# A change to a kernel

A Trainium2 kernel in raw Bass. Each change is traced through the code before it is run; then its result is given, and at the end why.

## The inputs

From the reference program:

~~~python
D_MODEL = 1024
BATCH = 1
SEQ = 256
DEPTH = 2
GRID_W = 64
HEAD_DIM = 64
EPS = 1e-6
ROPE_THETA = 10000.0
Q_BLOCK = 128
NEG_INF = -1e30
NA_HEADS = 4
NA_WIN_ROWS = 8
NA_WIN_COLS = 16
GQA_Q_HEADS = 6
GQA_KV_HEADS = 2
DIL_GROUPS = ((128, 1), (512, 4), (2048, 16))
DIL_HEADS_PER_GROUP = 2
DIL_HEADS = len(DIL_GROUPS) * DIL_HEADS_PER_GROUP
QA_W = NA_HEADS * HEAD_DIM
QB_W = GQA_Q_HEADS * HEAD_DIM
QC_W = DIL_HEADS * HEAD_DIM
KA_W = NA_HEADS * HEAD_DIM
KB_W = GQA_KV_HEADS * HEAD_DIM
KC_W = DIL_HEADS * HEAD_DIM
Q_W = QA_W + QB_W + QC_W
KV_W = KA_W + KB_W + KC_W
N_BRANCHES = 3
GATE_W = N_BRANCHES * D_MODEL
IN_W = Q_W + 2 * KV_W + GATE_W
BR_A = NA_HEADS * HEAD_DIM
BR_B = GQA_Q_HEADS * HEAD_DIM
BR_C = DIL_HEADS_PER_GROUP * HEAD_DIM
BRANCH_W = BR_A + BR_B + BR_C
FFN_DIM = 2816
N_EXPERTS = 8
TOP_K = 2
EXPERT_DIM = 3584
kernel_name = 'hybrid_gated_mixer_encoder'
_drawn_inputs = setup_inputs
def setup_inputs(seed: int = 0) -> dict:
    key = jax.random.key(seed)
    ks = jax.random.split(key, 12)
    n_dense = (DEPTH + 1) // 2
    n_moe = DEPTH // 2
    f32 = jnp.float32
    nrm = jax.random.normal
    x = nrm(ks[0], (BATCH, SEQ, D_MODEL), f32)
    norm_gains = 1.0 + 0.1 * nrm(ks[1], (DEPTH, 2, D_MODEL), f32)
    w_in = nrm(ks[2], (DEPTH, D_MODEL, IN_W), f32) * D_MODEL ** -0.5
    qk_gains = 1.0 + 0.1 * nrm(ks[3], (DEPTH, 3, 2, HEAD_DIM), f32)
    na_rpb = 0.1 * nrm(ks[4], (DEPTH, NA_HEADS, 2 * NA_WIN_ROWS - 1, 2 * NA_WIN_COLS - 1), f32)
    branch_scale = jnp.concatenate([
        jnp.full((BR_A,), BR_A ** -0.5, f32),
        jnp.full((BR_B,), BR_B ** -0.5, f32),
        jnp.full((BR_C,), BR_C ** -0.5, f32)])
    w_branch = nrm(ks[5], (DEPTH, BRANCH_W, D_MODEL), f32) * branch_scale[None, :, None]
    w_out = nrm(ks[6], (DEPTH, D_MODEL, D_MODEL), f32) * D_MODEL ** -0.5
    ffn_w_gu = nrm(ks[7], (n_dense, D_MODEL, 2 * FFN_DIM), f32) * D_MODEL ** -0.5
    ffn_w_down = nrm(ks[8], (n_dense, FFN_DIM, D_MODEL), f32) * FFN_DIM ** -0.5
    moe_router = nrm(ks[9], (n_moe, D_MODEL, N_EXPERTS), f32) * D_MODEL ** -0.5
    moe_w_gu = nrm(ks[10], (n_moe, N_EXPERTS, D_MODEL, 2 * EXPERT_DIM), f32) * D_MODEL ** -0.5
    moe_w_down = nrm(ks[11], (n_moe, N_EXPERTS, EXPERT_DIM, D_MODEL), f32) * EXPERT_DIM ** -0.5
    return {'x': x, 'norm_gains': norm_gains, 'w_in': w_in, 'qk_gains': qk_gains,
            'na_rpb': na_rpb, 'w_branch': w_branch, 'w_out': w_out,
            'ffn_w_gu': ffn_w_gu, 'ffn_w_down': ffn_w_down, 'moe_router': moe_router,
            'moe_w_gu': moe_w_gu, 'moe_w_down': moe_w_down}
def setup_inputs(seed=0):
    import zlib
    import numpy as np
    out = dict(_drawn_inputs(seed))
    spreads = {}
    factors = {}
    for name, (base, spread) in spreads.items():
        noise = np.random.default_rng([zlib.crc32(name.encode()), seed]).standard_normal(out[name].shape)
        drawn = base * np.exp(spread * noise) if base else spread * noise
        out[name] = __import__('jax').numpy.asarray(drawn.astype(out[name].dtype))
    for name, factor in factors.items():
        out[name] = (out[name] * factor).astype(out[name].dtype)
    return out
~~~

## The kernel

This version passes the check below. Parts that the changes do not touch are left out, as marked.

~~~python
from contextlib import ExitStack
import numpy as np
import concourse.bass as bass
from concourse import mybir
F32 = mybir.dt.float32
F32R = mybir.dt.float32r
I32 = mybir.dt.int32
ALU = mybir.AluOpType
ACT = mybir.ActivationFunctionType
AX_X = mybir.AxisListType.X
P = 128
SEQ, D_MODEL, DEPTH = 256, 1024, 2
BLOCKS = SEQ // P
DC = D_MODEL // P
# ... lines 15 to 18 left out
SCALE = HEAD ** -0.5
# ... lines 20 to 37 left out
EXPERTS, EXPERT_DIM = 8, 3584
SLOTS = 96
# ... lines 40 to 51 left out
TOKENS = 32
TOKEN_GROUPS = SLOTS // TOKENS
# ... lines 54 to 57 left out
STREAMS = 4
PARTS = 2
Y_STREAM = D_MODEL // STREAMS
STREAM = (COLS, EXPERT_DIM // STREAMS - COLS)
ACT_COL = (0, STREAM[0])
CHUNKS = [STREAMS * width // P for width in STREAM]
# ... lines 64 to 77 stand in the diff
C_ROPE = C_COLM + GRID_W
C_ZERO = C_ROPE + 2 * 2 * BLOCKS * HEAD
C_END = C_ZERO + D_MODEL
ROWS = SLOTS
NO_ROW = EXPERTS * ROWS
NO_Y = NO_ROW - ROWS
def softmax_units():
    v0 = 0
# ... lines 86 to 102 left out
DUOS = [(v, g) for v in range(NV) for g in range(len(UNITS[2 * v][0]))]
# ... lines 104 to 118 left out
    for layer in range(DEPTH):
        tiles += [("qkv", layer, n) for n in range(QKV_TILES)]
        tiles += [("gate", layer, n) for n in range(GATE_TILES)]
# ... lines 122 to 137 left out
DOWN = down_tiles()
# ... lines 139 to 142 left out
    for part in range(PARTS):
        for kind in "gu":
# ... lines 145 to 153 left out
def build(nc, x_in, norm_gains, w_in, qk_gains, na_rpb, w_branch, w_out, ffn_w_gu, ffn_w_down,
# ... lines 155 to 165 left out
    with ExitStack() as ctx:
        def sb(name, cols, dt=F32, scope=ctx):
            return scope.enter_context(nc.sbuf_tensor(name, [P, cols], dt))
# ... lines 169 to 172 left out
        def sem(name):
            return ctx.enter_context(nc.semaphore(name))
        bank = [ctx.enter_context(nc.psum_tensor(f"bank{i}", [P, 512], F32)) for i in range(8)]
# ... lines 176 to 178 left out
        (b_raw, b_hi), (b2_raw, b_lo) = sb_split("b", DC * SEQ), sb_split("b2", DC * SEQ)
        x_sb = sb("x_sb", BLOCKS * D_MODEL)
        h_sb = sb("h_sb", BLOCKS * D_MODEL)
        cst = sb("cst", C_BAND)
        qk_gain = sb("qk_gain", 6 * HEAD)
# ... lines 184 to 190 stand in the diff
        head_ss = sb("head_ss", BLOCKS * QK_HEADS)
        head_rstd = sb("head_rstd", BLOCKS * QK_HEADS)
        neg_max = sb("neg_max", NU * BLOCKS)
        exp_sum = sb("exp_sum", NU * BLOCKS)
# ... lines 195 to 214 left out
        late = sb("late", D_MODEL)
# ... lines 216 to 227 left out
        hT = [pair(a_hi, a_lo, DC * SEQ, SEQ), pair(b_hi, b_lo, DC * SEQ, SEQ)]
# ... lines 229 to 232 left out
        pickedT = a_raw[:, D_MODEL:D_MODEL + DC * SLOTS].rearrange("p (c t) -> p c t", t=SLOTS)
# ... lines 234 to 246 left out
        rope_a, rope_b = prob_area, probT_rope[:, 0:6 * SEQ]
        probT = probT_rope[:, 0:8 * SEQ].rearrange("p (s e c t) -> p s e c t", s=2, e=2, c=2)
# ... lines 249 to 255 stand in the diff
        esum = exp_sum[:, :].rearrange("p (u b) -> p u b", b=BLOCKS)
        rsum = exp_rsum[:, :].rearrange("p (u b) -> p u b", b=BLOCKS)
        ident = cst[:, C_IDENT:C_IDENT + P]
# ... lines 259 to 265 stand in the diff
        mod16 = attn_cst[:, C_MOD16 - C_BAND:C_COLM - C_BAND]
        colmask = attn_cst[:, C_COLM - C_BAND:C_ROPE - C_BAND]
        rope_cs = attn_cst[:, C_ROPE - C_BAND:C_ZERO - C_BAND].rearrange("p (r s b d) -> p r s b d", r=2, s=2, b=BLOCKS)
        ffn_act = [score_area[:, i * 512:(i + 1) * 512] for i in range(2)]
        at = [TOKEN_GROUPS * STREAM[0]]
# ... lines 271 to 283 stand in the diff
        row_at = rows_f[:, two * EXPERTS:(two + BLOCKS) * EXPERTS].rearrange("p (b e) -> p b e", b=BLOCKS)
        row_f = rows_f[:, (two + BLOCKS) * EXPERTS:]
        pairs = sorting[:, 0:EXPERTS * EXPERTS].rearrange("p (a b) -> p a b", b=EXPERTS)
        count, key, order, lowest, highest, position, cap, margin, is_last = [
# ... lines 288 to 291 left out
            "p (k b) -> p k b", k=2)
# ... lines 293 to 300 stand in the diff
        lo_ready = sem("lo_ready")
        w_used = sem("w_used")
        gainT_done, gainT_ready = sem("gainT_done"), sem("gainT_ready")
        sumsq_done, rstd_ready = sem("sumsq_done"), sem("rstd_ready")
        h_ready, xT_done = sem("h_ready"), sem("xT_done")
        hT_hi_ready, hT_ready = sem("hT_hi_ready"), sem("hT_ready")
# ... lines 307 to 318 left out
        sigmoid_done, y_done, y_read = sem("sigmoid_done"), sem("y_done"), sem("y_read")
# ... lines 320 to 330 stand in the diff
        rows_zeroed, ranks_ready, dispatched, picked_loaded = (
            sem("rows_zeroed"), sem("ranks_ready"), sem("dispatched"), sem("picked_loaded"))
# ... lines 333 to 336 left out
        dve_step = sem("dve_step")
        pool_step = sem("pool_step")
        expert_rank = sem("expert_rank")
# ... lines 340 to 419 left out
        def passes(eng, first_picks, body, next_round=None):
# ... lines 421 to 430 left out
            if OVER:
                eng.wait_ge(most_ready, 1)
                count = eng.value_load(most[0:1, 0:1], min_val=0, max_val=2 * SEQ)
# ... lines 434 to 439 left out
        def _(sp):
# ... lines 441 to 475 left out
            def load_tile(j, e):
# ... lines 477 to 484 left out
                part, first, n = DOWN[t]
# ... lines 486 to 535 left out
            if OVER:
                sp.wait_ge(most_ready, 1)
                count = sp.value_load(most[0:1, 0:1], min_val=0, max_val=2 * SEQ)
# ... lines 539 to 546 left out
        def _(pool):
            steps = [0]
            def own(ins):
                steps[0] += 1
                ins.then_inc(pool_step, 1)
                pool.wait_ge(pool_step, steps[0])
# ... lines 553 to 566 left out
            def norm_power(k):
                for b in range(BLOCKS):
# ... lines 569 to 571 left out
                    nc.gpsimd.tensor_tensor(rstd[:, b:b + 1], first, neg_half[:, 0:1], ALU.pow).then_inc(rstd_ready, 1)
            def head_power(layer, n):
# ... lines 574 to 577 left out
                half = neg_half[:, 0:BLOCKS * (hi - lo)].rearrange("p (b h) -> p b h", b=BLOCKS)
                nc.gpsimd.tensor_tensor(hr[:, :, lo:hi], v, half, ALU.pow).then_inc(head_rstd_ready, 1)
# ... lines 580 to 602 left out
            def bias_mask(layer):
                pool.wait_ge(bias_loaded, 16 * BLOCKS * 2 * NA_HEADS * (layer + 1))
                v = bias_sb[:, :].rearrange("p (n c) -> p n c", c=GRID_W)
                nc.gpsimd.tensor_tensor(v, v, colmask.unsqueeze(1).broadcast_to([P, v.shape[1], GRID_W]),
                                        ALU.add).then_inc(bias_ready, 1)
            for layer in range(DEPTH):
# ... lines 609 to 617 left out
                if layer + 1 < DEPTH:
                    pool.wait_ge(score_masked, MASKED * (layer + 1))
                    load_bias(layer + 1)
                norm_power(2 * layer + 1)
# ... lines 622 to 631 stand in the diff
            own(nc.gpsimd.tensor_scalar(row_at, position.unsqueeze(1).broadcast_to([P, BLOCKS, EXPERTS]),
                                        float(ROWS), None, ALU.mult))
            own(nc.gpsimd.tensor_tensor(row_at, row_at, ranks, ALU.add))
            own(nc.gpsimd.tensor_tensor(rank, ranks, cap.unsqueeze(1).broadcast_to([P, BLOCKS, EXPERTS]), ALU.subtract))
# ... lines 636 to 647 left out
            pool.wait_ge(h_scaled, BLOCKS)
# ... lines 649 to 654 left out
            pool.wait_ge(y_stored, Y_ZEROED + 16 * STREAMS * (EXPERTS - 1))
# ... lines 656 to 659 left out
        def _(act):
            gains_by_layer = qk_gains.rearrange("l a b d -> l (a b d)")
            split = Splitter(act, "hi")
            def norm_squares(k):
                for b in range(BLOCKS):
                    if k == 0:
                        act.wait_ge(x_loaded[b], 16)
                    for half in range(2):
                        if k:
                            act.wait_ge(x_ready, 4 * (k - 1) + 2 * b + half + 1)
                            act.wait_ge(rstd_ready, BLOCKS * k)
                        cols = slice(half * 512, (half + 1) * 512)
                        nc.scalar.activation(h[:, b, cols], x[:, b, cols], ACT.Square, scale=D_MODEL ** -0.5,
                                             accum_out=sumsq[:, 2 * b + half:2 * b + half + 1]).then_inc(sumsq_done, 1)
            def hT_hi(k):
                for c in range(DC):
                    if c < 4:
                        act.wait_ge(xT_done, 4 * k + c + 1)
                    else:
                        act.wait_ge(hT_ready, DC * k + c - 3)
# ... lines 680 to 708 left out
                last_tile = used(layer, "gate", p)
# ... lines 710 to 713 left out
            def exponents(layer, u):
                v, e = divmod(u, 2)
                act.wait_ge(max_ready, NU * layer + u + 1)
                for b in range(BLOCKS):
                    if UNITS[u][3] == "B":
                        src, scale = score_bank(DUOS.index((v, 0)), e)[:, b * SEQ:(b + 1) * SEQ], SCALE
                    else:
                        src, scale = soft(u)[:, b, :], 1.0
# ... lines 722 to 748 left out
            for layer in range(DEPTH):
# ... lines 750 to 798 left out
                split.dense(used(layer, "out", OUT_TILES - 1))
# ... lines 800 to 809 stand in the diff
                        gate_tile = used(layer // 2, "g", s)
                        split.dense(gate_tile + 2)
# ... lines 812 to 817 left out
                        if layer == 0 and s == 6:
                            act.dma_start(picked_rows[NO_ROW:NO_ROW + P, :], constants[:, C_ZERO:C_END]).then_inc(rows_zeroed, 16)
# ... lines 820 to 826 left out
                            act.wait_ge(ffn_act_ready, s - 1)
# ... lines 828 to 843 stand in the diff
                for part in range(PARTS):
                    act.wait_ge(w_used, moe_used(item, MOE_PLACE[("g", part, DC - 1)]))
                    for b in range(groups):
                        nc.scalar.activation(act_cols(b, part), bank[b][:, 0:STREAM[part]], ACT.Silu).then_inc(silu_done, 1)
# ... lines 848 to 850 left out
                if first:
                    act.wait_ge(y_stored, item * 16 * STREAMS + Y_ZEROED)
                for b in order:
# ... lines 854 to 858 left out
                    if not (first and more):
                        nc.scalar.copy(y_hi[:, cols], y_place(b)).then_inc(y_hi_ready, 1)
                    elif b == order[0]:
                        nc.scalar.copy(y_raw[:, cols], y_place(b)).then_inc(last_y_copied, 1)
                    elif b == order[1]:
                        nc.scalar.copy(y_raw[:, cols], y_place(b)).then_inc(y_copied, TOKEN_GROUPS + 1 - groups)
            passes(act, first_picks, expert)
        @block.vector
        def _(dve):
            steps = [0]
            def own(ins):
                steps[0] += 1
                ins.then_inc(dve_step, 1)
                dve.wait_ge(dve_step, steps[0])
            def norm_apply(k):
                for b in range(BLOCKS):
                    dve.wait_ge(rstd_ready, BLOCKS * k + b + 1)
# ... lines 876 to 879 left out
                if k == 0:
                    dve.wait_ge(gainT_done, 1)
                    nc.vector.tensor_copy(gainT[:, :], bank[0][:, 0:2 * DEPTH * DC]).then_inc(gainT_ready, 1)
                    dve.wait_ge(gainT_ready, 1)
                    split.dense(1)
                for c in range(DC):
# ... lines 886 to 889 left out
                    last.then_inc(hT_ready, 1)
# ... lines 891 to 991 left out
            def merge(layer, m):
# ... lines 993 to 998 left out
                if m >= 2:
                    dve.wait_ge(merged_ready, k - 1)
# ... lines 1001 to 1003 left out
                nc.vector.tensor_tensor(gate_yc[s], c[:, 0:SEQ], gatesT[:, 2 * DC + m, :], ALU.mult).then_inc(y_read, 1)
                dve.wait_ge(y_read, k + 1)
                own(nc.vector.tensor_tensor(gate_yab[s], gate_y[s][:, 0, :], gate_y[s][:, 1, :], ALU.add))
                nc.vector.tensor_tensor(gate_sum[s], gate_yab[s], gate_yc[s], ALU.add).then_inc(merged_sum, 1)
            def merged_lo_part(layer, m):
# ... lines 1009 to 1019 stand in the diff
                        dve.wait_ge(residual_done, 3 * k + i + 1)
# ... lines 1021 to 1023 left out
                    nc.vector.tensor_tensor(v, v, bank[i][:, :], ALU.add).then_inc(x_ready, 1)
            split = Splitter(dve, "lo")
            for layer in range(DEPTH):
# ... lines 1027 to 1051 left out
                for m in range(0, DC, 2):
# ... lines 1053 to 1056 left out
                    if not last:
                        split.dense(used(layer, "branch", m // 2) + 2)
                    merged_lo_part(layer, m)
                    merged_lo_part(layer, m + 1)
# ... lines 1061 to 1073 stand in the diff
                        if s >= 2:
                            dve.wait_ge(w_used, used(layer // 2, "d", s - 2))
                        hi, lo = [v[:, s % 2].rearrange("p j t -> p (j t)") for v in ffn_actT]
                        own(nc.vector.tensor_copy(hi, ffn_act[s % 2]))
                        nc.vector.tensor_tensor(lo, ffn_act[s % 2], hi, ALU.subtract).then_inc(ffn_act_ready, 1)
                    last_tile = used(layer // 2, "d", FFN_STEPS - 1)
                    split.dense(last_tile + 1)
                    add_residual(2 * layer + 1, last_tile)
# ... lines 1082 to 1126 stand in the diff
                own(nc.vector.tensor_tensor(pairs, key.unsqueeze(1).broadcast_to([P, EXPERTS, EXPERTS]),
                                            key.unsqueeze(2).broadcast_to([P, EXPERTS, EXPERTS]), ALU.is_lt))
                own(nc.vector.tensor_reduce(order, pairs, AX_X, ALU.add))
# ... lines 1130 to 1135 left out
                nc.vector.scalar_tensor_tensor(out=margin, in0=count, scalar=float(SLOTS), in1=cap,
                                               op0=ALU.add, op1=ALU.subtract).then_inc(position_ready, 1)
                dve.wait_ge(position_ready, 1)
                nc.vector.tensor_reduce(most[:, 0:1], margin, AX_X, ALU.max).then_inc(most_ready, 1)
                own(nc.vector.tensor_tensor(pairs, position.unsqueeze(1).broadcast_to([P, EXPERTS, EXPERTS]),
                                            iota8.unsqueeze(2).broadcast_to([P, EXPERTS, EXPERTS]), ALU.is_equal))
                own(nc.vector.tensor_copy(is_last, pairs[:, EXPERTS - 1, :]))
# ... lines 1143 to 1156 stand in the diff
                    dve.wait_ge(w_used, moe_used(item, MOE_PLACE[("u", part, DC - 1)]))
                    for b in range(groups):
                        dve.wait_ge(silu_done, units(item, first) + (part * groups + b + 1))
                        v = act_cols(b, part)
                        nc.vector.tensor_tensor(v, v, bank[3 + b][:, 0:STREAM[part]], ALU.mult).then_inc(act_ready, 1)
                def act_out(part):
                    for b in range(groups):
                        dve.wait_ge(act_ready, units(item, first) + (part * groups + b + 1))
                        nc.vector.transpose(actT[part][:, b], act_cols(b, part).rearrange("p (t c) -> p c t", t=TOKENS))\
                            .then_inc(actT_ready, 1)
                def add_rows(b):
                    dve.wait_ge(scattered, (on_chip(item) - 1) * BLOCKS + (b + 1))
                    for s in range(STREAMS):
                        v = x[:, b, s * Y_STREAM:(s + 1) * Y_STREAM]
                        nc.vector.scalar_tensor_tensor(out=v, in0=bank[SCATTER_BANKS[b][s]][:, 0:Y_STREAM],
                                                       scalar=gate_now[:, b:b + 1], in1=v,
                                                       op0=ALU.mult, op1=ALU.add).then_inc(banks_read, 1)
                def add_came(i):
                    k, b = divmod(i, BLOCKS)
                    dve.wait_ge(came_ready, 16 * 2 * BLOCKS)
                    nc.vector.scalar_tensor_tensor(out=x[:, b, :], in0=came[i], scalar=(w0, w1)[k][:, b:b + 1], in1=x[:, b, :],
                                                   op0=ALU.mult, op1=ALU.add).then_inc(dve_step, 1)
# ... lines 1179 to 1181 left out
                if scatters:
                    if first:
                        choose_tokens(last_two[:, 0])
                    else:
                        dve.wait_ge(banks_read, (on_chip(item) - 1) * BLOCKS * STREAMS)
                    nc.vector.tensor_copy(gate_now, last_two[:, 1] if first else gate_x[:, e, :]).then_inc(gate_now_ready, 1)
# ... lines 1188 to 1201 left out
                if scatters:
                    for n, b in enumerate(y_order(groups)):
                        cols = slice(b * Y_STREAM, (b + 1) * Y_STREAM)
                        dve.wait_ge(y_hi_ready, y_units(item, first) + (n + 1))
                        nc.vector.tensor_tensor(y_lo[:, cols], y_place(b), y_hi[:, cols], ALU.subtract).then_inc(y_ready, 1)
# ... lines 1207 to 1223 left out
        def _(pe):
# ... lines 1225 to 1234 left out
            def product(place, lhs, rhs, first, last):
                nc.tensor.matmul(place, lhs[0], rhs[0], start=first, stop=False)
                nc.tensor.matmul(place, lhs[0], rhs[1], start=False, stop=False)
                return nc.tensor.matmul(place, lhs[1], rhs[0], start=False, stop=last)
# ... lines 1239 to 1300 left out
            def attention(layer):
# ... lines 1302 to 1323 left out
                        gate_w[0] = dense_tile("gate", layer, p, DC)
# ... lines 1325 to 1390 left out
                def project_out(n):
                    w = dense_tile("out", layer, n, 2)
                    pe.wait_ge(merged_ready, DC * layer + 2 * n + 2)
# ... lines 1394 to 1408 left out
            def dense_ffn(layer):
                def gate_up(s):
                    for g, kind in enumerate("gu"):
# ... lines 1412 to 1414 left out
                        for j in range(2):
                            for c in range(DC):
                                if s == 0 and g == 0 and j == 0:
                                    pe.wait_ge(hT_ready, DC * (2 * layer + 1) + c + 1)
# ... lines 1419 to 1431 left out
                down(FFN_STEPS - 1)
# ... lines 1433 to 1464 stand in the diff
                        last.then_inc(picked_done, 1)
# ... lines 1466 to 1473 left out
            def first_picks(item, first):
                pe.wait_ge(h_scaled, BLOCKS)
                gather(item, first)
            def expert(item, e, more, first):
# ... lines 1478 to 1480 left out
                def places():
                    pe.wait_ge(choose_ready, on_chip(item) + 1)
# ... lines 1483 to 1489 left out
                def up(kind, part, after=None):
                    first_bank, width = 3 * "gu".index(kind), STREAM[part]
# ... lines 1492 to 1500 stand in the diff
                            pe.wait_ge(act_ready, units(item, first) + part * groups)
                        if kind == "u" and part == 0 and c == 0 and scatters:
                            pe.wait_ge(placeT_ready, on_chip(item))
                        for b in range(groups):
                            if kind == "g" and part == 0 and c == 0 and b == TOKEN_GROUPS - 1 and first:
                                pe.wait_ge(last_y_copied, item + 1)
# ... lines 1507 to 1513 left out
                def down(t):
                    w = moe_tile(item, "d", t, 0)
                    if t == 0:
                        if first:
                            pe.wait_ge(y_copied, item * 2 + 2)
                        pe.wait_ge(silu_done, units(item + 1, first))
                        pe.wait_ge(actT_ready, units(item, first) + groups)
                    part, first_chunk, n_chunks = DOWN[t]
# ... lines 1522 to 1560 left out
def constant_table():
    t = np.zeros((P, C_END), np.float32)
    p = np.arange(P)
    t[:, C_IDENT:C_IDENT + P] = np.eye(P)
    t[:, C_TRI:C_TRI + P] = p[:, None] < p[None, :]
# ... lines 1566 to 1572 stand in the diff
        near = np.abs(k[None, :] - (b * P + p)[:, None]) <= side
        t[:, C_BAND + b * SEQ:C_BAND + (b + 1) * SEQ] = np.where(near, 0, NEG)
    t[:, C_MOD4:C_MOD16] = np.where(np.arange(4)[None, :] == (p % 4)[:, None], 0, NEG)
# ... lines 1576 to 1608 left out
        args.append(nc.dram_tensor(name, a.shape, mybir.dt.from_np(a.dtype), kind="ExternalInput").ap())
# ... lines 1610 to 1613 left out
~~~

## The check

Each version is built for the chip and then run in the instruction-level simulator with its race detector on. The run must end, and the outputs must be finite and agree with the reference within bounds. A version can fail by a data race, a semaphore race, a deadlock, NaN or inf, wrong values, a read of memory that it has not written, or a refusal by the build. The simulator fills memory that was never written with NaN and refuses most reads of bytes that still belong to an earlier tile.

## Change 1, to the kernel above

~~~diff
--- before.py
+++ after.py
@@ -64,14 +64,20 @@
 PART_COL = (0, STREAMS * STREAM[0])
 MOE_RING = 16
 SCATTER_BANKS = ((3, 4, 5, 2), (6, 7, 0, 1))
+PICK_BANK = 6
 SINGLES = 4
+RANK_SHIFT = 1000.0
 C_IDENT = 0
 C_TRI = C_IDENT + P
 C_ONES = C_TRI + P
 C_IOTA = C_ONES + P
 C_IOTA8 = C_IOTA + SLOTS
 C_SPARE = C_IOTA8 + EXPERTS
-C_BAND = C_SPARE + 2 * BLOCKS
+C_SUM = C_SPARE + 2 * BLOCKS
+C_BELOW = C_SUM + EXPERTS
+C_SECOND = C_BELOW + EXPERTS * EXPERTS
+C_SHIFTED = C_SECOND + 2 * EXPERTS
+C_BAND = C_SHIFTED + SLOTS
 C_MOD4 = C_BAND + BLOCKS * SEQ
 C_MOD16 = C_MOD4 + 4
 C_COLM = C_MOD16 + 16
@@ -184,7 +190,7 @@
         gain_rows = sb("gain_rows", P)
         gainT = sb("gainT", 2 * DEPTH * DC)
         router_sb = sb("router_sb", DC * EXPERTS)
-        router_hi, router_lo = sb("router_hi", DC * EXPERTS, F32R), sb("router_lo", DC * EXPERTS, F32R)
+        router_wide = sb("router_wide", DC * TOKENS)
         neg_half = sb("neg_half", BLOCKS * QK_HEADS)
         sumsq = sb("sumsq", 2 * BLOCKS)
         rstd = sb("rstd", BLOCKS)
@@ -249,7 +255,7 @@
         tab = probT_rope[:, 6 * SEQ:].rearrange("p (k s b d) -> p k s b d", k=4, s=2, b=BLOCKS)
         qkg = qk_gain[:, :].rearrange("p (a b d) -> p a b d", a=3, b=2)
         gains = gainT[:, :].rearrange("p (k c) -> p k c", c=DC)
-        router, *router_parts = [v[:, :].rearrange("p (c e) -> p c e", c=DC) for v in (router_sb, router_hi, router_lo)]
+        router, router_scaled = [v[:, :].rearrange("p (c e) -> p c e", c=DC) for v in (router_sb, router_wide)]
         ss = head_ss[:, :].rearrange("p (b h) -> p b h", b=BLOCKS)
         hr = head_rstd[:, :].rearrange("p (b h) -> p b h", b=BLOCKS)
         nmax = neg_max[:, :].rearrange("p (u b) -> p u b", b=BLOCKS)
@@ -259,7 +265,11 @@
         tri = cst[:, C_TRI:C_TRI + P]
         ones = cst[:, C_ONES:C_ONES + P]
         iota = cst[:, C_IOTA:C_IOTA + SLOTS]
-        spare_row = cst[:, C_SPARE:C_BAND]
+        spare_row = cst[:, C_SPARE:C_SUM]
+        sum_parts = cst[:, C_SUM:C_BELOW]
+        below = cst[:, C_BELOW:C_SECOND].rearrange("p (e f) -> p e f", f=EXPERTS)
+        at_second, at_first = [cst[:, C_SECOND + i * EXPERTS:C_SECOND + (i + 1) * EXPERTS] for i in range(2)]
+        shifted = cst[:, C_SHIFTED:C_BAND]
         iota8 = cst[:, C_IOTA8:C_IOTA8 + EXPERTS]
         band = attn_cst[:, 0:C_MOD4 - C_BAND].rearrange("p (b k) -> p b k", b=BLOCKS)
         mod4 = attn_cst[:, C_MOD4 - C_BAND:C_MOD16 - C_BAND]
@@ -271,13 +281,14 @@
         def cut(n):
             at[0] += n
             return b_raw[:, at[0] - n:at[0]]
-        gain_row = late[:, :]
+        xT = b_raw[:, :].rearrange("p (b c t) -> p b c t", b=BLOCKS, t=P)
+        logit_parts = b2_raw[:, 0:SEQ]
         choose = cut(BLOCKS * SLOTS).rearrange("p (b t) -> p b t", b=BLOCKS)
-        logitsT = cut(SEQ)[0:EXPERTS, :]
         gate_now = cut(BLOCKS)
         def route_tile(i):
             return route[:, i * BLOCKS * EXPERTS:(i + 1) * BLOCKS * EXPERTS].rearrange("p (b e) -> p b e", b=BLOCKS)
-        lg, eq, cand, is_first, lg2, is_second, sel, gate, rank, gate_t, rank_t = [route_tile(i) for i in range(11)]
+        lg, eq, cand, is_first, beats, is_second, sel, gate, rank, gate_t, rank_t = [route_tile(i) for i in range(11)]
+        duels = b2_raw[:, SEQ:SEQ + 2 * BLOCKS * EXPERTS * EXPERTS].rearrange("p (k b e f) -> p k b e f", k=2, b=BLOCKS, f=EXPERTS)
         rank_x, gate_x = [v.rearrange("p b e -> p (b e)").rearrange("p (e b) -> p e b", b=BLOCKS) for v in (rank_t, gate_t)]
         two = 2 * BLOCKS
         row_of = rows_f[:, 0:two * EXPERTS].rearrange("p (k b e) -> p k b e", k=2, b=BLOCKS)
@@ -293,8 +304,8 @@
         def pick_tile(i):
             return pick[:, i * BLOCKS:(i + 1) * BLOCKS]
         x_loaded, ident_loaded, gains_loaded, cst_loaded = [sem(f"x_block{b}_loaded") for b in range(BLOCKS)], sem("ident_loaded"), sem("gains_loaded"), sem("cst_loaded")
-        router_loaded, router_hi_ready, router_ready = sem("router_loaded"), sem("router_hi_ready"), sem("router_ready")
-        logitsT_done, logitsT_ready = sem("logitsT_done"), sem("logitsT_ready")
+        router_loaded, router_zeroed, router_ready = sem("router_loaded"), sem("router_zeroed"), sem("router_ready")
+        xT_copied, logit_parts_done, logit_parts_ready = [sem("xT_copied_dve"), sem("xT_copied_act")], sem("logit_parts_done"), sem("logit_parts_ready")
         qk_gain_loaded, bias_loaded = sem("qk_gain_loaded"), sem("bias_loaded")
         slot_landed = [sem(f"slot{i}_landed") for i in range(MOE_RING)]
         hi_ready = sem("hi_ready")
@@ -320,11 +331,11 @@
         merged_sum, merged_hi_ready, merged_ready = sem("merged_sum"), sem("merged_hi_ready"), sem("merged_ready")
         residual_done, x_ready = sem("residual_done"), sem("x_ready")
         ffn_silu_done, ffn_act_ready = sem("ffn_silu_done"), sem("ffn_act_ready")
-        logits_done, gap_ready, gap_exp, sel_ready, rank_done, most_ready = (
-            sem("logits_done"), sem("gap_ready"), sem("gap_exp"), sem("sel_ready"), sem("rank_done"), sem("most_ready"))
+        logits_done, gap_ready, gap_exp, sel_ready, rank_done, count_done, most_ready = (
+            sem("logits_done"), sem("gap_ready"), sem("gap_exp"), sem("sel_ready"), sem("rank_done"), sem("count_done"), sem("most_ready"))
         choose_ready, gate_now_ready, picked_done, picked_ready = (
             sem("choose_ready"), sem("gate_now_ready"), sem("picked_done"), sem("picked_ready"))
-        gain_row_loaded, h_scaled = sem("gain_row_loaded"), sem("h_scaled")
+        h_scaled = sem("h_scaled")
         position_ready, who_ready = sem("position_ready"), sem("who_ready")
         y_copied, y_stored, came_ready = sem("y_copied"), sem("y_stored"), sem("came_ready")
         last_y_done, last_y_copied = sem("last_y_done"), sem("last_y_copied")
@@ -622,10 +633,6 @@
                 if layer + 1 < DEPTH:
                     pool.wait_ge(ffn_act_ready, FFN_STEPS // 2)
                     bias_mask(layer + 1)
-            pool.wait_ge(gain_row_loaded, 16)
-            pool.wait_ge(xT_done, 4 * 2 * DEPTH)
-            for b in range(BLOCKS):
-                nc.gpsimd.tensor_tensor(h[:, b, :], h[:, b, :], gain_row, ALU.mult).then_inc(h_scaled, 1)
             pool.wait_ge(ranks_ready, 1)
             pool.wait_ge(position_ready, 1)
             ranks = rank_x.rearrange("p e b -> p b e")
@@ -800,10 +807,9 @@
                 for m in range(DC - 2, DC):
                     merged_hi_part(layer, m)
                 split.dense(used(layer, "out", OUT_TILES - 1) + 2)
+                norm_squares(2 * layer + 1)
                 if layer == DEPTH - 1:
-                    act.wait_ge(merged_ready, DEPTH * DC)
-                    act.dma_start(gain_row, norm_gains[layer, 1].partition_broadcast(P)).then_inc(gain_row_loaded, 16)
-                norm_squares(2 * layer + 1)
+                    break
                 hT_hi(2 * layer + 1)
                 if layer % 2 == 0:
                     for s in range(FFN_STEPS):
@@ -828,16 +834,25 @@
                         nc.scalar.activation(ffn_act[s % 2], ffn_bank(s, 0)[:, :], ACT.Silu)\
                             .then_inc(ffn_silu_done, 1)
                     split.dense(used(layer // 2, "d", FFN_STEPS - 1) + 2)
+            act.wait_ge(xT_done, 4 * (2 * DEPTH - 1) + 3)
+            nc.scalar.copy(xT[:, 1, 0:4, :].rearrange("p c t -> p (c t)"), bank[6][:, :]).then_inc(xT_copied[1], 1)
+            act.wait_ge(xT_done, 4 * 2 * DEPTH)
+            nc.scalar.copy(xT[:, 1, 4:6, :].rearrange("p c t -> p (c t)"), bank[7][:, 0:2 * P]).then_inc(xT_copied[1], 1)
+            for b in range(BLOCKS):
+                act.wait_ge(rstd_ready, BLOCKS * (2 * DEPTH - 1) + b + 1)
+                nc.scalar.activation(h[:, b, :], x[:, b, :], ACT.Copy, scale=rstd[:, b:b + 1]).then_inc(h_scaled, 1)
             act.wait_ge(gap_ready, 1)
             nc.scalar.activation(pick_tile(5), pick_tile(4), ACT.Exp).then_inc(gap_exp, 1)
-            def picked_out(item, n):
+            def picked_out(item, n, first_bank=0):
                 for g in range(2):
                     act.wait_ge(picked_done, item * 2 + (g + 1))
-                    nc.scalar.copy(pickedT[:, 4 * g:4 * g + 4, 0:n],
-                                   bank[g][:, 0:4 * SLOTS].rearrange("p (c t) -> p c t", c=4)[:, :, 0:n])\
-                        .then_inc(picked_ready, 1)
+                    for c in range(4 * g, 4 * g + 4):
+                        at = c % 4 * SLOTS
+                        last = nc.scalar.activation(pickedT[:, c, 0:n], bank[first_bank + g][:, at:at + n], ACT.Copy,
+                                                    scale=gains[:, 2 * DEPTH - 1, c:c + 1])
+                    last.then_inc(picked_ready, 1)
             def first_picks(item, first):
-                picked_out(item, SLOTS)
+                picked_out(item, SLOTS, PICK_BANK if first else 0)
             def expert(item, e, more, first):
                 groups = GROUPS[e] if first else TOKEN_GROUPS
                 order = y_order(groups)
@@ -1009,11 +1024,13 @@
                 dve.wait_ge(merged_hi_ready, DC * layer + m + 1)
                 nc.vector.tensor_tensor(mergedT[1][:, m, :], gate_sum[m % 2], mergedT[0][:, m, :], ALU.subtract)\
                     .then_inc(merged_ready, 1)
-            def split_router():
+            def scale_router():
+                nc.vector.memset(router_wide[:, :], 0.0).then_inc(router_zeroed, 1)
                 dve.wait_ge(router_loaded, 16)
-                nc.vector.tensor_copy(router_hi[:, :], router_sb[:, :]).then_inc(router_hi_ready, 1)
-                dve.wait_ge(router_hi_ready, 1)
-                nc.vector.tensor_tensor(router_lo[:, :], router_sb[:, :], router_hi[:, :], ALU.subtract).then_inc(router_ready, 1)
+                dve.wait_ge(router_zeroed, 1)
+                nc.vector.tensor_tensor(router_scaled[:, :, 0:EXPERTS], router,
+                                        gains[:, 2 * DEPTH - 1, :].unsqueeze(2).broadcast_to([P, DC, EXPERTS]), ALU.mult)\
+                    .then_inc(router_ready, 1)
             def add_residual(k, last_tile):
                 for i in range(4):
                     if i < 3:
@@ -1061,13 +1078,15 @@
                 last_tile = used(layer, "out", OUT_TILES - 1)
                 split.dense(last_tile + 1)
                 add_residual(2 * layer, last_tile)
+                if layer == DEPTH - 1:
+                    break
                 norm_apply(2 * layer + 1)
                 if layer % 2 == 0:
                     for s in range(FFN_STEPS):
                         up_tile = used(layer // 2, "u", s)
                         split.dense(up_tile + 2)
                         if layer == 0 and s == 0:
-                            split_router()
+                            scale_router()
                         dve.wait_ge(ffn_silu_done, s + 1)
                         dve.wait_ge(w_used, up_tile)
                         own(nc.vector.tensor_tensor(ffn_act[s % 2], ffn_act[s % 2], ffn_bank(s, 1)[:, :], ALU.mult))
@@ -1082,45 +1101,60 @@
             v0, i0, v1, i1, gap, ex, den, w0, w1 = [pick_tile(i) for i in range(9)]
             def spread(v):
                 return v.unsqueeze(2).broadcast_to([P, BLOCKS, EXPERTS])
-            def greatest(logits, value, index, onehot):
-                own(nc.vector.tensor_reduce(value, logits, AX_X, ALU.max))
-                own(nc.vector.tensor_tensor(eq, logits, spread(value), ALU.is_ge))
-                own(nc.vector.scalar_tensor_tensor(out=cand, in0=eq, scalar=-float(EXPERTS),
-                                                   in1=iota8.unsqueeze(1).broadcast_to([P, BLOCKS, EXPERTS]),
-                                                   op0=ALU.mult, op1=ALU.add))
-                own(nc.vector.tensor_reduce(index, cand, AX_X, ALU.min))
-                own(nc.vector.tensor_tensor(onehot, cand, spread(index), ALU.is_equal))
-            dve.wait_ge(logitsT_done, 1)
-            nc.vector.tensor_copy(logitsT, bank[0][0:EXPERTS, 0:SEQ]).then_inc(logitsT_ready, 1)
+            for half in range(2):
+                dve.wait_ge(xT_done, 4 * (2 * DEPTH - 1) + half + 1)
+                nc.vector.tensor_copy(xT[:, 0, 4 * half:4 * half + 4, :].rearrange("p c t -> p (c t)"), bank[4 + half][:, :])\
+                    .then_inc(xT_copied[0], 1)
+            dve.wait_ge(xT_done, 4 * 2 * DEPTH + 1)
+            nc.vector.tensor_copy(xT[:, 1, 6:8, :].rearrange("p c t -> p (c t)"), bank[3][:, 0:2 * P]).then_inc(xT_copied[0], 1)
+            dve.wait_ge(logit_parts_done, 1)
+            nc.vector.tensor_copy(logit_parts, bank[0][:, 0:SEQ]).then_inc(logit_parts_ready, 1)
             dve.wait_ge(logits_done, 1)
             own(nc.vector.tensor_copy(lg, bank[0][:, SEQ:SEQ + BLOCKS * EXPERTS].rearrange("p (b e) -> p b e", b=BLOCKS)))
-            greatest(lg, v0, i0, is_first)
-            own(nc.vector.scalar_tensor_tensor(out=lg2, in0=is_first, scalar=-3e38, in1=lg, op0=ALU.mult, op1=ALU.add))
-            greatest(lg2, v1, i1, is_second)
-            nc.vector.tensor_tensor(gap, v1, v0, ALU.subtract).then_inc(gap_ready, 1)
-            nc.vector.tensor_tensor(sel, is_first, is_second, ALU.add).then_inc(sel_ready, 1)
-            dve.wait_ge(gap_exp, 1)
-            own(nc.vector.tensor_scalar(den, ex, 1.0, None, ALU.add))
-            own(nc.vector.reciprocal(w0, den))
-            own(nc.vector.tensor_tensor(w1, ex, w0, ALU.mult))
-            own(nc.vector.tensor_tensor(eq, is_first, spread(w0), ALU.mult))
-            own(nc.vector.tensor_tensor(cand, is_second, spread(w1), ALU.mult))
-            own(nc.vector.tensor_tensor(gate, eq, cand, ALU.add))
-            nc.vector.tensor_copy(gate_x, gate.rearrange("p b e -> p e b")).then_inc(y_copied, 2)
-            nc.vector.memset(gate_now, 0.0).then_inc(last_y_copied, 1)
-            dve.wait_ge(rank_done, 1)
-            own(nc.vector.scalar_tensor_tensor(out=rank, in0=bank[1][:, 0:BLOCKS * EXPERTS].rearrange("p (b e) -> p b e", b=BLOCKS),
-                                               scalar=1000.0, in1=sel, op0=ALU.add, op1=ALU.mult))
-            nc.vector.tensor_scalar(rank_x, rank.rearrange("p b e -> p e b"), -1000.0, None, ALU.add).then_inc(ranks_ready, 1)
-            dve.wait_ge(ranks_ready, 1)
-            nc.vector.tensor_copy(count, bank[1][:, BLOCKS * EXPERTS:(BLOCKS + 1) * EXPERTS]).then_inc(expert_rank, 1)
+            won, lost = duels[:, 0], duels[:, 1]
+            square_shape = [P, BLOCKS, EXPERTS, EXPERTS]
+            own(nc.vector.tensor_tensor(won, lg.unsqueeze(2).broadcast_to(square_shape),
+                                        lg.unsqueeze(3).broadcast_to(square_shape), ALU.is_ge))
+            own(nc.vector.tensor_tensor(won, won, below.unsqueeze(1).broadcast_to(square_shape), ALU.mult))
+            own(nc.vector.tensor_tensor(lost, won, won.rearrange("p b e f -> p b f e"), ALU.subtract))
+            own(nc.vector.tensor_reduce(beats, lost, AX_X, ALU.add))
+            nc.vector.tensor_tensor(sel, beats, at_second.unsqueeze(1).broadcast_to([P, BLOCKS, EXPERTS]), ALU.is_le)\
+                .then_inc(sel_ready, 1)
+            own(nc.vector.tensor_tensor(is_first, beats, at_first.unsqueeze(1).broadcast_to([P, BLOCKS, EXPERTS]), ALU.is_equal))
+            dve.wait_ge(sel_ready, 1)
+            own(nc.vector.tensor_tensor(is_second, sel, is_first, ALU.subtract))
             def over_slots(v):
                 return v.unsqueeze(2).broadcast_to([P, BLOCKS, SLOTS])
+            dve.wait_ge(rank_done, 1)
+            own(nc.vector.scalar_tensor_tensor(out=rank, in0=bank[2][:, 0:BLOCKS * EXPERTS].rearrange("p (b e) -> p b e", b=BLOCKS),
+                                               scalar=RANK_SHIFT, in1=sel, op0=ALU.add, op1=ALU.mult))
+            nc.vector.tensor_tensor(choose, shifted.unsqueeze(1).broadcast_to([P, BLOCKS, SLOTS]),
+                                    over_slots(rank[:, :, 0]), ALU.is_equal).then_inc(choose_ready, 1)
+            nc.vector.tensor_scalar(rank_x, rank.rearrange("p b e -> p e b"), -RANK_SHIFT, None, ALU.add).then_inc(ranks_ready, 1)
+            dve.wait_ge(count_done, 1)
+            nc.vector.tensor_copy(count, bank[2][:, BLOCKS * EXPERTS:(BLOCKS + 1) * EXPERTS]).then_inc(expert_rank, 1)
+            own(nc.vector.tensor_tensor(cand, is_second, is_first, ALU.subtract))
+            own(nc.vector.tensor_tensor(cand, cand, lg, ALU.mult))
+            own(nc.vector.tensor_reduce(gap, cand, AX_X, ALU.add))
+            dve.wait_ge(rstd_ready, BLOCKS * 2 * DEPTH)
+            nc.vector.tensor_tensor(gap, gap, rstd[:, :], ALU.mult).then_inc(gap_ready, 1)
+            dve.wait_ge(expert_rank, 1)
+            dve.wait_ge(ranks_ready, 1)
+            nc.vector.memset(gate_now, 0.0).then_inc(last_y_copied, 1)
+            def weigh_tokens():
+                dve.wait_ge(gap_exp, 1)
+                own(nc.vector.tensor_scalar(den, ex, 1.0, None, ALU.add))
+                own(nc.vector.reciprocal(w0, den))
+                own(nc.vector.tensor_tensor(w1, ex, w0, ALU.mult))
+                own(nc.vector.tensor_tensor(eq, is_first, spread(w0), ALU.mult))
+                own(nc.vector.tensor_tensor(cand, is_second, spread(w1), ALU.mult))
+                own(nc.vector.tensor_tensor(gate, eq, cand, ALU.add))
+                nc.vector.tensor_copy(gate_x, gate.rearrange("p b e -> p e b")).then_inc(y_copied, 2)
+                dve.wait_ge(y_copied, 2)
             def choose_tokens(ranks):
                 nc.vector.tensor_tensor(choose, iota.unsqueeze(1).broadcast_to([P, BLOCKS, SLOTS]),
                                         over_slots(ranks), ALU.is_equal).then_inc(choose_ready, 1)
             def sort_experts():
-                dve.wait_ge(expert_rank, 1)
                 own(nc.vector.scalar_tensor_tensor(out=key, in0=count, scalar=float(EXPERTS), in1=iota8,
                                                    op0=ALU.mult, op1=ALU.add))
                 own(nc.vector.memset(key[:, 0:1], float(2 * EXPERTS * SEQ)))
@@ -1143,14 +1177,16 @@
                 own(nc.vector.tensor_tensor(pairs, pairs, iota8.unsqueeze(1).broadcast_to([P, EXPERTS, EXPERTS]), ALU.mult))
                 own(nc.vector.tensor_reduce(key, pairs, AX_X, ALU.add))
                 nc.vector.tensor_copy(who[:, :], key).then_inc(who_ready, 1)
+                weigh_tokens()
                 for k, v in enumerate((rank_x, gate_x)):
                     own(nc.vector.tensor_tensor(last_parts[:, k], v.rearrange("p e b -> p b e"),
                                                 is_last.unsqueeze(1).broadcast_to([P, BLOCKS, EXPERTS]), ALU.mult))
                     own(nc.vector.tensor_reduce(last_two[:, k], last_parts[:, k], AX_X, ALU.add))
             def first_picks(item, first):
-                choose_tokens(rank_x[:, 0, :])
                 if first:
                     sort_experts()
+                else:
+                    choose_tokens(rank_x[:, 0, :])
             def expert(item, e, more, first):
                 groups = GROUPS[e] if first else TOKEN_GROUPS
                 def act_product(part):
@@ -1433,32 +1469,48 @@
             for layer in range(DEPTH):
                 norm_transposes(2 * layer)
                 attention(layer)
+                if layer == DEPTH - 1:
+                    break
                 norm_transposes(2 * layer + 1)
                 if layer % 2 == 0:
                     dense_ffn(layer)
+            k = 2 * DEPTH - 1
+            for b in range(BLOCKS):
+                for half in range(2):
+                    pe.wait_ge(x_ready, 4 * (k - 1) + 2 * b + half + 1)
+                    for c in range(4):
+                        split = b == BLOCKS - 1 and half == 1
+                        place = bank[3][:, (c - 2) * P:(c - 1) * P] if split and c >= 2 else bank[4 + 2 * b + half][:, c * P:(c + 1) * P]
+                        last = nc.tensor.transpose(place, x[:, b, (4 * half + c) * P:(4 * half + c + 1) * P], ident)
+                        if c == 3 or (split and c == 1):
+                            last.then_inc(xT_done, 1)
             pe.wait_ge(router_ready, 1)
-            for c in range(DC):
-                pe.wait_ge(hT_ready, DC * (2 * DEPTH - 1) + c + 1)
-                last = product(bank[0][0:EXPERTS, 0:SEQ], [v[:, c, :] for v in router_parts],
-                               [v[:, c, :] for v in hT[1]], c == 0, c == DC - 1)
-            last.then_inc(logitsT_done, 1)
-            pe.wait_ge(logitsT_ready, 1)
+            for half in range(2):
+                pe.wait_ge(xT_copied[0], 2 + half)
+                pe.wait_ge(xT_copied[1], 1 + half)
+                for s in range(STREAMS):
+                    c = 4 * half + s
+                    last = nc.tensor.matmul(bank[0][s * TOKENS:(s + 1) * TOKENS, 0:SEQ], router_scaled[:, c, :], xT[:, :, c, :],
+                                            start=half == 0, stop=half == 1)
+            last.then_inc(logit_parts_done, 1)
+            pe.wait_ge(logit_parts_ready, 1)
             for b in range(BLOCKS):
-                last = nc.tensor.transpose(bank[0][:, SEQ + b * EXPERTS:SEQ + (b + 1) * EXPERTS],
-                                           logitsT[:, b * P:(b + 1) * P], ident[0:EXPERTS, 0:EXPERTS])
+                last = nc.tensor.matmul(bank[0][:, SEQ + b * EXPERTS:SEQ + (b + 1) * EXPERTS],
+                                        logit_parts[:, b * P:(b + 1) * P], sum_parts, start=True, stop=True)
             last.then_inc(logits_done, 1)
             pe.wait_ge(sel_ready, 1)
             sel = route_tile(6)
-            nc.tensor.matmul(bank[1][:, 0:EXPERTS], tri, sel[:, 0, :], start=True, stop=True)
-            nc.tensor.matmul(bank[1][:, EXPERTS:2 * EXPERTS], ones, sel[:, 0, :], start=True, stop=False)
-            nc.tensor.matmul(bank[1][:, EXPERTS:2 * EXPERTS], tri, sel[:, 1, :], start=False, stop=True)
-            nc.tensor.matmul(bank[1][:, 2 * EXPERTS:3 * EXPERTS], ones, sel[:, 0, :], start=True, stop=False)
-            nc.tensor.matmul(bank[1][:, 2 * EXPERTS:3 * EXPERTS], ones, sel[:, 1, :], start=False, stop=True).then_inc(rank_done, 1)
+            nc.tensor.matmul(bank[2][:, 0:EXPERTS], tri, sel[:, 0, :], start=True, stop=True)
+            nc.tensor.matmul(bank[2][:, EXPERTS:2 * EXPERTS], tri, sel[:, 1, :], start=True, stop=False)
+            nc.tensor.matmul(bank[2][:, EXPERTS:2 * EXPERTS], ones, sel[:, 0, :], start=False, stop=True).then_inc(rank_done, 1)
+            nc.tensor.matmul(bank[2][:, 2 * EXPERTS:3 * EXPERTS], ones, sel[:, 0, :], start=True, stop=False)
+            nc.tensor.matmul(bank[2][:, 2 * EXPERTS:3 * EXPERTS], ones, sel[:, 1, :], start=False, stop=True).then_inc(count_done, 1)
             def gather(item, first=False):
                 pe.wait_ge(choose_ready, 1 if first else on_chip(item) + 1)
+                first_bank = PICK_BANK if first else 0
                 for c in range(DC):
                     for b in range(BLOCKS):
-                        last = nc.tensor.matmul(bank[c // 4][:, (c % 4) * SLOTS:(c % 4 + 1) * SLOTS],
+                        last = nc.tensor.matmul(bank[first_bank + c // 4][:, (c % 4) * SLOTS:(c % 4 + 1) * SLOTS],
                                                 h[:, b, c * P:(c + 1) * P], choose[:, b, :],
                                                 start=(b == 0), stop=(b == BLOCKS - 1))
                     if c % 4 == 3:
@@ -1492,9 +1544,11 @@
                     for c in range(DC):
                         w = moe_tile(item, kind, part, c)
                         if kind == "g" and part == 0 and c == 0:
-                            pe.wait_ge(picked_ready, item * 2 + 2)
+                            pe.wait_ge(picked_ready, 1 if first and e == 0 else item * 2 + 2)
                             if not first:
                                 pe.wait_ge(banks_read, (on_chip(item) - 1) * BLOCKS * STREAMS)
+                        if first and e == 0 and kind == "g" and part == 0 and c == DC // 2:
+                            pe.wait_ge(picked_ready, 2)
                         if kind == "g" and part and c == 0:
                             pe.wait_ge(silu_done, units(item, first) + part * groups)
                         if kind == "u" and part and c == 0:
@@ -1566,7 +1620,12 @@
     t[:, C_ONES:C_ONES + P] = 1
     t[:, C_IOTA:C_IOTA + SLOTS] = np.arange(SLOTS)
     t[:, C_IOTA8:C_IOTA8 + EXPERTS] = np.arange(EXPERTS)
-    t[:, C_SPARE:C_BAND] = NO_ROW + P * np.arange(2 * BLOCKS)[None, :] + p[:, None]
+    t[:, C_SPARE:C_SUM] = NO_ROW + P * np.arange(2 * BLOCKS)[None, :] + p[:, None]
+    t[:, C_SUM:C_BELOW] = (p % TOKENS)[:, None] == np.arange(EXPERTS)[None, :]
+    t[:, C_BELOW:C_SECOND] = (np.arange(EXPERTS)[None, :] < np.arange(EXPERTS)[:, None]).reshape(1, -1)
+    t[:, C_SECOND:C_SECOND + EXPERTS] = np.arange(EXPERTS) - (EXPERTS - 2)
+    t[:, C_SECOND + EXPERTS:C_SHIFTED] = np.arange(EXPERTS) - (EXPERTS - 1)
+    t[:, C_SHIFTED:C_BAND] = RANK_SHIFT + np.arange(SLOTS)
     k = np.arange(SEQ)
     side = DIL_GROUPS[0][0] // 2
     for b in range(BLOCKS):
~~~

### Trace

1. Hunks in order.
- Constants: `PICK_BANK = 6`, `RANK_SHIFT`, and 8+64+16+96 = 184 new `cst` columns.
- `router_hi/lo` give way to `router_wide` (8*32 columns).
- New views: `xT` over `b_raw`; `logit_parts` and `duels` over `b2_raw`. `logitsT` and `gain_row` go.
- Semaphores: `router_zeroed`, `xT_copied` (two), `logit_parts_done/ready` and `count_done` are added; `gain_row_loaded` goes.
- Pool no longer multiplies h by the gain.
- ACT breaks before `hT_hi(3)`, copies banks 6 and 7 into `xT`, writes h with `scale=rstd`, and applies the gain in `picked_out`.
- DVE: `scale_router`, break before `norm_apply(3)`, banks 4, 5 and 3 into `xT`, top-2 by duels, early `choose`, `weigh_tokens` later.
- PE: raw x transposes, router product in four column strips of bank 0, ranks and counts in bank 2, first gather in banks 6 and 7, split `picked_ready` wait.
- Table: rows for the new constants.

2. Space: 184*4 = 736 bytes plus 1024 for `router_wide`, less 512 for the two router halves, is +1248 bytes per partition. The total cannot be formed, and the growth is small. `attn_cst` views subtract `C_BAND`, so they shift consistently.

3. Router. `memset(router_wide)` raises `router_zeroed`, which is awaited before the product writes columns 0:8 of each 32. `gains[:, 3, :]` is written earlier by DVE under `gainT_ready`. Columns 8..31 stay zero, so no unwritten weight is read.

4. x transposes. Before them `xT_done` is 12. Block 0 gives 13 (bank 4) and 14 (bank 5); block 1 gives 15 (bank 6), 16 (bank 7, c = 0, 1) and 17 (bank 3, c = 2, 3). Does any reader touch a bank still being written? DVE waits 13, 14, 17 for banks 4, 5, 3; ACT waits 15 and 16 for banks 6 and 7. At 16 PE moves to bank 3, so the bank 7 read is clear. Bank 3 was read by the residual add; `x_ready` 12 precedes that half, and closes it.

5. Does writing `xT` over b hit an out-projection operand? The first transposes are issued after the attention matmuls. The Trainium skill's tensor engine page says matmuls complete in program order, so `xT_done` 13 covers the earlier PE reads.

6. Router product. Half 0 needs `xT_copied[0]` 2 and `xT_copied[1]` 1: both DVE block-0 halves and ACT's c = 0..3 of block 1. Half 1 needs 3 and 2, which adds c = 6, 7 and c = 4, 5. Each s writes its own quadrant of bank 0, with start at half 0 only, so no strip clears another's bits. `sum_parts` is 1 where p % 32 == e, so the second matmul adds the four strips per token. `logit_parts_ready` orders it after the copy out of bank 0.

7. Top two. `won[e,f]` is lg[f] >= lg[e] with f < e. `beats[e]` equals the number beating e minus (7 - e). First is e - 7, matching `at_first`; the top two are at most e - 6, matching `at_second`. The gap is (v1 - v0) on raw logits, then times rstd, which is right because x is unnormalised. Each chained DVE op is followed by `own` or an explicit wait.

8. h. ACT squares write h; rstd 7 and 8 follow `sumsq_done`, so the later copy into h is ordered. PE and Pool both wait for `h_scaled` 2. The gain moves to `pickedT` per c, a [P, 1] scale, and contraction index c*128 + p matches `gains[:, 3, c]`.

9. Ranks. PE order after `sel_ready`: tri*sel0 into bank 2 columns 0:8, tri*sel1 then ones*sel0 into 8:16 with `.then_inc(rank_done, 1)`; then, without any wait, ones*sel0 (`start=True`) and ones*sel1 into bank 2 columns 16:24, ending with `count_done`. DVE does `dve.wait_ge(rank_done, 1)` and at once reads `bank[2][:, 0:BLOCKS * EXPERTS]`. What keeps matmuls four and five away from that read? PE waits on nothing between `rank_done` and them, and DVE waits for `count_done` only later, before copying `count`. The columns differ, 0:16 against 16:24, but the bank and all four quadrants are the same.

10. The Trainium skill's PSUM page states that a TensorE write and a VectorE read in one bank and quadrant at once are a collision even at disjoint columns, and says to guard by bank. Before the change all five matmuls preceded `rank_done`, so the DVE read was behind every one. Can DVE be late enough to avoid it? After `sel` it does two small ops, `is_first` and `is_second`, while PE runs three fp32 matmuls; it can well be waiting at `rank_done` when PE goes on. In any case no semaphore orders the pair. The suspicion stands.

11. First gather. `choose` is `shifted` == rank + 1000, and unselected rows hold 0, so no false match. The `choose` write over `xT` follows `rank_done`, hence PE's last `xT` read. Banks 6 and 7 were copied before `xT_copied` let the router product run. ACT reads bank 6 while PE fills bank 7, which are separate banks.

12. Expert 0. Gate c = 0..3 needs `picked_ready` 1, c = 4 needs 2, matching groups g = 0 and 1. Gate bank 2 waits for `last_y_copied` 1, raised after `expert_rank`, hence after the bank 2 count read. Bank 0 was read for `lg` before `sel_ready`.

13. Deadlock? Item 0's down waits for `y_copied` 2, raised in `weigh_tokens`, which waits for `gap_exp`. ACT does that exp before `picked_out`, after `gap_ready`; `gap_ready` needs only DVE, PE's counts and rstd. No cycle appears. ACT's own later increments of `y_copied` come only after PE has passed its wait, so they cannot meet the DVE wait for 2.

14. Weighing. The arithmetic, the new operands and the waits close, except in step 9: the DVE read of bank 2 after `rank_done` against PE's two count matmuls into that bank. The care taken to send c = 2, 3 to bank 3 in step 4 shows the separation that step 9 lacks. The remaining doubt is whether the detector judges by bank or by bytes. The forecast is a PSUM bank conflict, reported as a race, at the rank read.

Verdict before the run: it fails with a data race (chance of passing: 36 in 100).

### Result

The version failed with a data race.

~~~text
PsumBankConflict: PSUM bank conflict (core 0): DVE READ(bank2) and the earlier PE WRITE(bank2) both use PSUM bank 2, partitions 0-31, and nothing orders them: the earlier instruction is PE instruction #3824 and engine DVE is only synchronized with PE instructions through #3822.
Prior Instruction I-10644 :  PE Matmult out=[dt.float32@bank2_set+16:[[512, 128], [1, 8]]] in=[dt.float32@route_set+104:[[176, 128], [1, 8]], dt.float32@cst_set+256:[[676, 128], [1, 128]]] start_tensor_calc=False stop_tensor_calc=True tile_size=(128, 128) tile_position=(0, 0)  update:S[count_done]++1
Current Instruction I-5858 : DVE TensorScalarPtr wait:S[rank_done]>=1 out=[dt.float32@route_set+128:[[176, 128], [1, 16]]] in=[dt.float32@bank2_set:[[512, 128], [1, 16]], 1000, dt.float32@route_set+96:[[176, 128], [1, 16]]] op0=AluOpType.add reverse0=False op1=AluOpType.mult reverse1=False apply_transpose=False is_tensor_scalar_addr=False is_scalar_tensor_tensor=True is_tensor_tensor_scan=False negate_second_output=False  update:S[dve_step]++1
~~~

## Trying a fix

Step 9 found it, with the rule in step 10. `I-10644` is the fifth matmul (`bank2_set+16`, `count_done`), PE #3824; `I-5858`, the rank read, is synchronized only through #3822. The counts need another bank: bank 1 is free and keeps the early rank read.

~~~diff
--- before.py
+++ after.py
@@ -1133,5 +1133,5 @@
             nc.vector.tensor_scalar(rank_x, rank.rearrange("p b e -> p e b"), -RANK_SHIFT, None, ALU.add).then_inc(ranks_ready, 1)
             dve.wait_ge(count_done, 1)
-            nc.vector.tensor_copy(count, bank[2][:, BLOCKS * EXPERTS:(BLOCKS + 1) * EXPERTS]).then_inc(expert_rank, 1)
+            nc.vector.tensor_copy(count, bank[1][:, BLOCKS * EXPERTS:(BLOCKS + 1) * EXPERTS]).then_inc(expert_rank, 1)
             own(nc.vector.tensor_tensor(cand, is_second, is_first, ALU.subtract))
             own(nc.vector.tensor_tensor(cand, cand, lg, ALU.mult))
@@ -1504,6 +1504,6 @@
             nc.tensor.matmul(bank[2][:, EXPERTS:2 * EXPERTS], tri, sel[:, 1, :], start=True, stop=False)
             nc.tensor.matmul(bank[2][:, EXPERTS:2 * EXPERTS], ones, sel[:, 0, :], start=False, stop=True).then_inc(rank_done, 1)
-            nc.tensor.matmul(bank[2][:, 2 * EXPERTS:3 * EXPERTS], ones, sel[:, 0, :], start=True, stop=False)
-            nc.tensor.matmul(bank[2][:, 2 * EXPERTS:3 * EXPERTS], ones, sel[:, 1, :], start=False, stop=True).then_inc(count_done, 1)
+            nc.tensor.matmul(bank[1][:, 2 * EXPERTS:3 * EXPERTS], ones, sel[:, 0, :], start=True, stop=False)
+            nc.tensor.matmul(bank[1][:, 2 * EXPERTS:3 * EXPERTS], ones, sel[:, 1, :], start=False, stop=True).then_inc(count_done, 1)
             def gather(item, first=False):
                 pe.wait_ge(choose_ready, 1 if first else on_chip(item) + 1)
~~~

After `rank_done` PE writes bank 1, so the rank read has bank 2 alone. The residual reads of bank 1 precede `x_ready` 12, which PE awaits. Expert 0's gate writes bank 1 after `picked_ready` 1, which follows `gap_ready`, raised by DVE after the count copy. No space or semaphore count changes. The risk is a second fault behind the first, in the early gather, the reused b regions or left-out lines; passing is likelier than not. Chance of passing: 77 in 100.

The patched version passed the check.

The run confirms the patch in the simulator; it was not run on a chip. It cures the fault: the rank read may still start before the counts, so no part of the change is given up, and no order is added. Of the count matmuls and the count read, no hunk was tested alone. Raising `rank_done` on the fifth matmul instead would also order the pair, but it would give up the early rank read. That bank 1 has no other user between the residual add and expert 0's gate rests partly on left-out lines.

## Why change 1 failed

The deciding rule is in the Trainium skill's PSUM page: accesses by two engines must be ordered per bank and quadrant, not per address. Before the change all five matmuls preceded `rank_done`, and that one wait protected the whole bank.

A chip is exposed too: that page says an overlap raises `PSUM_COLLISION` and mostly gives the reader wrong data, even at disjoint columns. Whether these short accesses overlap on a given run was not measured.

The trace in hindsight. The forecast was right, and steps 9 and 10 decided it. The result settles the doubt in step 14, whether the detector judges by bank or by bytes: it reports the conflict at disjoint columns. Step 5 on the out-projection operands and step 8 on `sumsq_done` lean partly on left-out lines. The closures of the transposes, the duels and the first gather agree with the patched version, which passed with those lines unchanged.

To carry over. When one completion semaphore is split so that a reader may start earlier, check that the matmuls now left behind the first increment write no bank and quadrant which that reader touches, even at other columns, unless a wait holds them until the read is done.
